# A change to a kernel

A Trainium2 kernel in Tile for eight cores. Each change is traced through the code before it is run; then its result is given, and at the end why.

## The inputs

From the reference program:

~~~python
D_MODEL = 1024
BATCH = 1
SEQ = 512
DEPTH = 2
N_MIXERS = 2
N_SSD = (DEPTH + 1) // 2
N_GMLP = DEPTH // 2
SSD_EXPAND = 2
SSD_INNER = SSD_EXPAND * D_MODEL
SSD_HEADDIM = 64
SSD_HEADS = SSD_INNER // SSD_HEADDIM
SSD_GROUPS = 8
SSD_STATE = 128
SSD_CONV_DIM = SSD_INNER + 2 * SSD_GROUPS * SSD_STATE
SSD_IN_DIM = 2 * SSD_INNER + 2 * SSD_GROUPS * SSD_STATE + SSD_HEADS
CONV_K = 4
CHUNK = 128
DT_MIN = 0.001
DT_MAX = 0.1
GMLP_INNER = 2 * D_MODEL
GMLP_GROUPS = 16
GMLP_GROUP_DIM = GMLP_INNER // GMLP_GROUPS
GMLP_CHUNK = 128
FFN_DIM = int(math.ceil((8 * D_MODEL / 3) / 256) * 256)
PLE_DIM = 256
RMS_EPS = 1e-6
LN_EPS = 1e-5
kernel_name = 'hybrid_ssd_gmlp_trunk'
_first_inputs = setup_float32
_narrow_inputs = setup_float32
~~~

The reference program's inputs, by name, type and shape, before any split over the cores:

~~~text
x: bfloat16 [1, 512, 1024]
p: bfloat16 [2, 1, 512, 256]
norm_mix: bfloat16 [2, 1024]
norm_ffn: bfloat16 [2, 1024]
ssd_w_in: bfloat16 [1, 1024, 6176]
ssd_conv_w: bfloat16 [1, 4, 4096]
ssd_conv_b: bfloat16 [1, 4096]
ssd_dt_bias: bfloat16 [1, 32]
ssd_a_log: bfloat16 [1, 32]
ssd_d: bfloat16 [1, 32]
ssd_norm_w: bfloat16 [1, 2048]
ssd_w_out: bfloat16 [1, 2048, 1024]
gmlp_w_in: bfloat16 [1, 1024, 4096]
gmlp_b_in: bfloat16 [1, 4096]
gmlp_ln_w: bfloat16 [1, 2048]
gmlp_ln_b: bfloat16 [1, 2048]
gmlp_w_s: bfloat16 [1, 16, 128, 128]
gmlp_b_s: bfloat16 [1, 16, 128]
gmlp_w_out: bfloat16 [1, 2048, 1024]
ffn_w_gate: bfloat16 [2, 1024, 2816]
ffn_w_up: bfloat16 [2, 1024, 2816]
ffn_w_down: bfloat16 [2, 2816, 1024]
ple_w_proj: bfloat16 [2, 256, 1024]
ple_norm: bfloat16 [2, 1024]
ple_gate_norm: bfloat16 [2, 1024]
ple_w_gate: bfloat16 [2, 1024, 1024]
final_norm: bfloat16 [1024]
~~~

## The kernel

This version passes the check below. Parts that the changes do not touch are left out, as marked.

~~~python
from concourse import mybir
import concourse.bass as bass
BF = mybir.dt.bfloat16
HF = mybir.dt.float16
F32 = mybir.dt.float32
ALU = mybir.AluOpType
ACT = mybir.ActivationFunctionType
AX = mybir.AxisListType
G = [list(range(8))]
W8 = ("core_a", "core_b", "hbm")
NP = 4
CP = 4 // NP
N = 128 * CP
NT = 16 * CP
BUFS = {"esq": 1, "ew": 1, "ot": 2, "rws": 1, "sqx": 1, "rwf": 1, "sg": 4, "g": 4, "gss": 4, "xd": 4, "wm": 4, "bt": 4, "xe": 3, "gs": 1, "cbm": 4, "gn": 4}
PART_TILES = ("a2s", "nsq", "nhw", "hns", "nrs", "mid", "hg", "pbase", "prb", "pth", "vv", "bst", "uu", "mv", "lrs", "vn", "gm", "dc")
ROW_TILES = ("esq", "ew", "rws", "rwf", "a2s", "nsq", "nhw", "nrs", "hns", "mid", "sg")
SSD_TILES = ("sqx", "rh", "dtv", "dtn", "cbm", "wm", "xd", "xe", "bt", "sd", "g", "y1", "gs", "gss", "gn")
HOP = {"PE": 0.2, "DVE": 0.13, "ACT": 0.13, "POOL": 0.13}
class Steps:
    def __init__(self):
        self.free = {"PE": 0.3, "DVE": 0.3, "ACT": 0.3, "POOL": 1.3, "DMA": 1.2}
        self.writes, self.live, self.done = {}, [], {}
        self.end, self.cols, self.filler, self.cur = 0.0, {}, None, None
        self.slots, self.held = {"a": [0.0] * 4, "t": [0.0] * 2, "s": [0.0] * 2}, {}
    def pe_rate(self, t):
        k = int((t + 8.6) / 3.4133)
        if self.cols.get(k - 1, 0) < 3060:
            return 1200.0
        return 2400.0 if self.cols.get(k - 2, 0) < 3060 else 1950.0
    def span(self, ap):
        dims = ap.ap
        width = dims[0][0] or 1
        lo = ap.offset % width if isinstance(ap.offset, int) else 0
        return lo, lo + sum((n - 1) * st for st, n in dims[1:]) + 1
    def ready(self, ap):
        lo, hi = self.span(ap)
        w = self.writes.get(ap.name, {})
        if (lo, hi) in w:
            return w[lo, hi]
        return max((t for (a, b), t in w.items() if a < hi and b > lo), default=0.0)
# ... lines 42 to 69 left out
    def alloc(self, tag, name, reads):
        if self.slots[tag]:
            self.slots[tag].remove(min(self.slots[tag]))
        self.held[name] = [tag, reads]
    def move(self, dst, src, nbytes, rate, lat, after=0.0):
        t = max(self.free["DMA"], after)
        if src is not None:
            t = max(t, self.ready(src) + 0.35)
            self.free["POOL"] = max(self.free["POOL"], self.ready(src)) + 0.1
        self.free["DMA"] = t + nbytes / rate
        self.end = max(self.end, self.free["DMA"] + lat)
        self.writes.setdefault(dst.name, {})[self.span(dst)] = self.free["DMA"] + lat
    def add(self, gen, prio, eng="PE", ready=0.0):
        self.live.append([gen, prio, ready, eng, None])
    def spawn(self, gen, eng, prio=0.5):
        self.add(gen, prio, eng, self.end)
    def fire(self, name, at=None):
        self.done[name] = self.end if at is None else at
    def start(self, th):
        t = max(th[2], self.free[th[3] if th[3] in self.free else "PE"])
        if th[3] not in self.free:
            for tag in th[3][2:]:
                t = max(t, min(self.slots[tag], default=1e9))
        return t
# ... lines 94 to 119 left out
    def __init__(self, steps, real, eng):
        self.steps, self.real, self.eng, self.last = steps, real, eng, None
    def __getattr__(self, op):
        f = getattr(self.real, op)
        def call(*a, **k):
            r = f(*a, **k)
            self.last = r
            if op in ("dma_start", "partition_id", "preload_act_table", "preload_act_table_set", "memset", "affine_select"):
                return r
            aps = [x for x in list(a) + [v for n, v in k.items() if n not in ("out", "accum_out")] if hasattr(x, "free_size")]
            outs = [k[n] for n in ("out", "accum_out") if n in k]
            if "out" not in k:
                outs, aps = [aps[0]] + outs, aps[1:]
            self.steps.note(self.eng, op, outs, aps)
            return r
# ... lines 135 to 151 left out
def kernel(tc, ins, outs):
    nc = tc.nc
    E = Steps()
    V, S, P, T = (Engine(E, r, e) for r, e in ((nc.vector, "DVE"), (nc.scalar, "ACT"), (nc.gpsimd, "POOL"), (nc.tensor, "PE")))
    out = outs[0]
    def dep(later, earlier):
        tc.add_manual_dep(
            later.ins,
            earlier.ins.name,
            mybir.DependencyInfo(mybir.DependencyClass.Sync, mybir.DependencyReason.DATA),
            reason="issue order",
        )
    with (
        tc.sbuf_pool(name="const", bufs=1) as cp,
        tc.sbuf_pool(name="common", bufs=3) as common,
        tc.psum_pool(name="ps", bufs=1) as ps,
    ):
        pools = [cp]
        late_cm = []
        tmp_cm = tc.sbuf_pool(name="tmp0", bufs=2)
        tmp0 = tmp_cm.__enter__()
        class wk:
            @staticmethod
            def tile(shape, dt, name):
                return (tmp0 if name in SSD_TILES else common if name in ROW_TILES else late_cm[1]).tile(shape, dt, name=name, bufs=BUFS.get(name, NP if name in PART_TILES else 2))
        early_cm = tc.sbuf_pool(name="early", bufs=1)
        ep = early_cm.__enter__()
        def ct(shape, dt=BF, name=None):
            return pools[-1].tile(shape, dt, name=name)
        def et(shape, dt=BF, name=None):
            return ep.tile(shape, dt, name=name)
        def pt(shape, dt=F32, tag="a", name="pa", reads=1):
            t = ps.tile(shape, dt, tag=tag, name=name, bufs={"a": 4, "t": 2, "s": 2}[tag])
            E.alloc(tag, t[:].name, reads)
            return t
        xr = et([128, 4, 1024], name="xr")
        xin = ins["x"][0].rearrange("(j p) d -> p j d", p=128)
# ... lines 189 to 195 left out
        def D(out, in_):
            r = nc.sync.dma_start(out=out, in_=in_)
            n = out.partition_size() * out.free_size() * 2
            run = in_.ap[-1][1] * 2
            E.move(out, None, n, 335e3 if run >= 512 else 180e3, 0.9, E.free["PE"] if E.live else 0.0)
            return r
# ... lines 202 to 251 left out
        V.memset(mhalf[:], -0.5)
        def rsqrt(dst, src):
            p, n = src.shape
            P.tensor_tensor(dst, src, mhalf[0:p, 0:n], ALU.pow)
        wg, wu, wd, wpg, wpp = [], [], [], [], []
        def load_ffn(l):
            g = ct([128, 8, 352], name=f"wg{l}")
            d1 = nc.sync.dma_start(out=g[:], in_=ins["ffn_w_gate"][l].rearrange("(k p) c -> p k c", p=128))
            u = ct([128, 8, 352], name=f"wu{l}")
            nc.sync.dma_start(out=u[:], in_=ins["ffn_w_up"][l].rearrange("(k p) c -> p k c", p=128))
            d = ct([128, 3, 1024], name=f"wd{l}")
            nc.sync.dma_start(out=d[:, 0:2, :], in_=ins["ffn_w_down"][l][0:256, :].rearrange("(k p) c -> p k c", p=128))
            nc.sync.dma_start(out=d[0:96, 2, :], in_=ins["ffn_w_down"][l][256:352, :])
            wg.append(g), wu.append(u), wd.append(d)
        def load_ple(l):
            pp = ct([128, 2, 1024], name=f"wpp{l}")
            nc.sync.dma_start(out=pp[:], in_=ins["ple_w_proj"][l].rearrange("(k p) c -> p k c", p=128))
            pg = ct([128, 8, 1024], name=f"wpg{l}")
            for q in range(2):
                nc.sync.dma_start(out=pg[:, 4 * q : 4 * q + 4, :], in_=ins["ple_w_gate"][l].rearrange("(k p) c -> p k c", p=128)[:, 4 * q : 4 * q + 4, :])
            wpp.append(pp), wpg.append(pg)
# ... lines 273 to 283 left out
        a2a_d, ag_d, st_d, fin_d = {}, {}, {}, {}
        shared = []
        for q in range(NP):
            for s in range(4):
                if s < 2:
                    a2a_d[s, q] = ct([128, 8, 8 * NT], HF if s == 0 else BF, name=f"a2a{s}_{q}")
                    ag_d[s, q] = ct([128, 8, 8, NT], HF, name=f"ag{s}_{q}")
                    shared += [a2a_d[s, q][:], ag_d[s, q][:]]
                else:
                    a2a_d[s, q], ag_d[s, q] = a2a_d[1, q], ag_d[s - 2, q]
            st_d[q] = ct([128, 8, 6 * CP], F32, name=f"st{q}")
            shared.append(st_d[q][:])
            for j in range(CP):
                fin_d[q, j] = ag_d[0, q][:].rearrange("p r o t -> p (r o t)").bitcast(BF)[:, 1024 * j : 1024 * j + 1024]
        with tc.collective(replica_groups=G, shared_outs=shared, sems=(8 + CP) * NP) as cc:
            sems = list(cc.sems)
            def send(dst, src, **kw):
                sem = sems.pop(0)
                n = dst.partition_size() * dst.free_size() * (4 if str(dst.dtype).endswith("32") else 2)
                E.move(dst, src, n, 360e3, 0.45)
                inc = cc.remote_dma_broadcast_einops(dst, src, remote_sem=sem, **kw)
                cc.wait_inc(sem, inc, acquire=[dst])
            pwm = pt([128, 256], F32, "s", "pss")
            for i in range(13):
                T.matmul(pwm[:], onesf[:], warm[:], start=True, stop=True)
            E.slots[E.held.pop(pwm[:].name)[0]].append(E.free["PE"])
            def start_fillers(tag):
                pw = pt([128, 256], F32, tag, "pss" if tag == "s" else "pt")
                def filler():
                    T.matmul(pw[:], onesf[:], warm[:], start=True, stop=True)
                E.filler = filler
# ... lines 315 to 328 left out
            nfin = vec[:, 56:64]
            def vecs(dst, src):
                n = dst.shape[1]
                pv = pt([128, n], BF, "t", "pt")
                T.transpose(pv[:], src[:], ident[0:n, 0:n])
                S.copy(dst[:], pv[:])
# ... lines 335 to 340 left out
            def x_stats(q):
                for j in (2 * q, 2 * q + 1):
                    sqx = wk.tile([128, 1024], BF, name="sqx")
                    S.activation(sqx[:], xr[:, j, :], ACT.Square, accum_out=ssx[:, j : j + 1])
            def x_half(q, ks):
                for k2 in ks:
                    px = pt([128, 2, 256], BF, "t", "pt", 2)
                    for kk in range(2):
                        k = 2 * k2 + kk
                        for jj in range(2):
                            T.transpose(px[:, kk, 128 * jj : 128 * jj + 128], xr[:, 2 * q + jj, 128 * k : 128 * k + 128], ident[:])
                    for kk in range(2):
                        k = 2 * k2 + kk
                        V.tensor_scalar(hnT[:, k, 256 * q : 256 * q + 256], px[:, kk, :], nmix[0][:, k : k + 1], None, ALU.mult)
            def x_rs(q):
                sl = slice(2 * q, 2 * q + 2)
                V.tensor_scalar(rsx[:, sl], ssx[:, sl], 1.0 / 1024, 1e-6, ALU.mult, ALU.add)
                rsqrt(rsx[:, sl], rsx[:, sl])
            def x_rsb(q):
                pb = pt([128, 256], F32, "s", "pss")
                for jj in range(2):
                    T.matmul(pb[:, 128 * jj : 128 * jj + 128], rsx[:, 2 * q + jj : 2 * q + jj + 1].to_broadcast((128, 128)), identf[:], start=True, stop=True)
                S.copy(rsb[:, 256 * q : 256 * q + 256], pb[:])
# ... lines 364 to 386 left out
            def decay_dt():
# ... lines 388 to 391 left out
                v = wk.tile([128, 4, 4], F32, name="dtv")
                na = wk.tile([128, 4, 4], F32, name="dtn")
# ... lines 394 to 399 left out
            def decay_da(v, na):
                V.scalar_tensor_tensor(dt[:], v[:], 0.0, na[:], ALU.max, ALU.add)
                V.tensor_tensor(dab[:], dt[:], bc4(aneg[:]), ALU.mult)
                pm = pt([128, 4, 12], F32, "s", "pss")
                for j in range(4):
                    for i, mt in enumerate((tri, stri, onesf)):
                        T.matmul(pm[:, j, 4 * i : 4 * i + 4], mt[:], dab[:, j, :], start=True, stop=True)
                S.activation(sm[:], pm[:], ACT.Exp)
            def decay_rh(j):
                rh = wk.tile([128, 4, 128], BF, name="rh")
                V.tensor_tensor(
                    rh[:],
                    tri[:].unsqueeze(1).to_broadcast((128, 4, 128)),
                    dab[:, j, :].unsqueeze(2).to_broadcast((128, 4, 128)),
                    ALU.mult,
                )
                return rh
            def decay_lm(j, rh):
                pl = pt([128, 512], F32, "s", "pss")
                T.matmul(pl[:], stri[:], rh[:], start=True, stop=True)
                S.activation(Lm[:, j, :], pl[:], ACT.Exp)
            def aneg_exp():
                S.activation(aneg[:], hv[:, 1, :], ACT.Exp)
            def aneg_neg():
                V.tensor_scalar(aneg[:], aneg[:], -1.0, None, ALU.mult)
# ... lines 425 to 445 left out
            def in_xbc(q, c):
                t0, N = 256 * q, 256
                w = (wx[:, :, 0:128], wx[:, :, 128:256], wb[:], wc[:])[c]
                pp = pt([128, N])
                for k in range(8):
                    T.matmul(pp[:], w[:, k, :], hnT[:, k, t0 : t0 + N], start=k == 0, stop=k == 7)
                return pp
            def pre_evac(q, c, pp):
                V.tensor_tensor(pre[:, c, 3 + 256 * q : 259 + 256 * q], pp[:], rsb[:, 256 * q : 256 * q + 256], ALU.mult)
# ... lines 455 to 459 left out
                def tail():
                    S.activation(xbc[:, c, t0 : t0 + N], pp[:], ACT.Silu, bias=vec1[:, 16 + c : 17 + c])
                    convs[q] += 1
                    if convs[q] == 4:
                        E.fire(f"conv{q}")
                    return
                    yield
                E.spawn(tail(), "ACT")
            convs = [0, 0]
            def in_z(j):
                pp = pt([128, 256])
                for k in range(8):
                    T.matmul(pp[:], hnT[:, k, 128 * j : 128 * j + 128], wz[:, k, :], start=k == 0, stop=k == 7)
                def tail():
                    S.activation(sz[:, j, :], pp[:], ACT.Silu, scale=rsx[:, j : j + 1])
                    E.fire(f"z{j}")
                    return
                    yield
                E.spawn(tail(), "ACT")
# ... lines 479 to 482 left out
            def state_chain():
                for j in range(3):
# ... lines 485 to 494 left out
                    if j < 2:
                        yield "POOL"
                        sd = wk.tile([128, 256], F32, name="sd")
                        P.tensor_tensor(h4(sd[:]), h4(st[:, j + 1, :]), hb(sm[:, j + 1, 8:12]), ALU.mult)
            def ssd_chunk(j):
                yield ("PEt", f"conv{j // 2}")
                cs = slice(128 * j, 128 * j + 128)
                B, C = xbc[:, 2, cs], xbc[:, 3, cs]
# ... lines 503 to 508 left out
                bts[j] = bt = wk.tile([128, 128], BF, name="bt")
                S.copy(bt[:], ptk[:, 256:384])
                yield ("DVE", 0)
                xd = wk.tile([128, 256], BF, name="xd")
                V.tensor_tensor(h4(xd[:]), h4(ptk[:, 0:256]), hb(dt[:, j, :]), ALU.mult)
                cbm = wk.tile([128, 128], BF, name="cbm")
                V.tensor_tensor(cbm[:], pcb, tri[:], ALU.mult)
                yield ("POOL", 0.45)
                if j < 3:
                    xes[j] = xe = wk.tile([128, 256], BF, name="xe")
# ... lines 519 to 521 left out
                wm = wk.tile([128, 4, 128], BF, name="wm")
# ... lines 523 to 532 left out
                g = wk.tile([128, 256], F32, name="g")
                if j > 0:
                    y1 = wk.tile([128, 256], F32, name="y1")
# ... lines 536 to 541 left out
                gs = wk.tile([128, 256], BF, name="gs")
                ss = wk.tile([128, 1], F32, name="gss")
# ... lines 544 to 549 left out
                gn = wk.tile([128, 256], HF, name="gn")
                V.tensor_scalar(gn[:], g[:], ss[:], None, ALU.mult)
                yield "PEt"
                pg = pt([128, 2, 128], HF, "t", "pt", 2)
                for m in range(2):
                    T.transpose(pg[:, m, :], gn[:, 128 * m : 128 * m + 128], identh[:])
                yield "ACT"
                S.activation(yT[:, 0, cs], pg[:, 0, :], ACT.Copy, scale=vec1[:, 20:21])
                yield ("DVE", 0)
                V.tensor_scalar(yT[:, 1, cs], pg[:, 1, :], vec1[:, 21:22], None, ALU.mult)
                E.fire(f"y{j}")
            def partial_send(s, q, rows, movs, prio):
                src = wk.tile([128, 8, 8, NT], HF if s == 0 else BF, "a2s")
                per = 512 // N
                left = [8 // per]
                def evac(o2, pp):
                    dst = src[:, :, per * o2 : per * o2 + per, :].rearrange("p s o t -> p o s t")
                    sv = pp[:].rearrange("p o (s t) -> p o s t", t=NT)
                    if o2 % 2:
                        S.copy(dst, sv)
                    else:
                        V.tensor_copy(dst, sv)
                    left[0] -= 1
                    if not left[0]:
                        E.fire(f"a2s{s}{q}")
                    return
                    yield
                for o2 in range(8 // per):
                    if o2:
                        yield ("PEa", 0)
                    pp = pt([128, per, N])
                    for oo in range(per):
                        if oo:
                            yield ("PE", 0)
                        o = per * o2 + oo
                        for i, (w, mv) in enumerate(zip(rows, movs)):
                            T.matmul(pp[:, oo, :], w[:, 128 * o : 128 * o + 128], mv, start=i == 0, stop=i == len(movs) - 1)
                    E.spawn(evac(o2, pp), "ACT" if o2 % 2 else "DVE")
                yield ("POOL", f"a2s{s}{q}")
                send(a2a_d[s, q][:], src[:].rearrange("p s o t -> p s (o t)"), rearrange="R p S f -> S p R f")
                E.cur[1] = prio
                E.fire(f"sent{s}{q}", E.free["POOL"])
            def rows_of(q):
                return h[:, :, NT * q : NT * q + NT]
            def reduce_rows(s, q):
                yield "PEa"
                pp = pt([128, 8, NT])
                for r in range(8):
                    T.matmul(pp[:].rearrange("p o t -> p (o t)"), ident[:], a2a_d[s, q][:, r, :], start=r == 0, stop=r == 7)
                yield "DVE"
                hr = rows_of(q)
                V.tensor_tensor(hr, hr, pp[:], ALU.add)
            def square_rows(q):
                sq = wk.tile([128, 8, NT], BF, name="nsq")
                S.activation(sq[:], rows_of(q), ACT.Square)
                return sq
            def spread(rs, nt):
                pb = pt([128, nt], F32, "s", "pss")
                T.matmul(pb[:], rs[:].to_broadcast((nt, 128)), identf[0:nt, 0:nt], start=True, stop=True)
                return pb
            def norm_rs(nt, sq, up=1.0):
                yield "PEs"
                pn = pt([nt, 1], F32, "s", "pss")
                for o in range(8):
                    T.matmul(pn[:], sq[:, o, :], onesf[:, 0:1], start=o == 0, stop=o == 7)
                yield "DVE"
                rs = wk.tile([nt, 1], F32, name="nrs")
                V.tensor_scalar(rs[:], pn[:], 1.0 / 1024 / up**2, 1e-6 / up**2, ALU.mult, ALU.add)
                yield "POOL"
                rsqrt(rs[:], rs[:])
                return rs
            def norm_send(s, q, w):
                yield "ACT"
                sq = square_rows(q)
                yield ("DVE", 0)
                hr = rows_of(q)
                hw = wk.tile([128, 8, NT], F32, name="nhw")
                V.tensor_tensor(hw[:], hr, w.unsqueeze(2).to_broadcast((128, 8, NT)), ALU.mult)
                rs = yield from norm_rs(NT, sq)
                yield "PEs"
                pb = spread(rs, NT)
                yield "DVE"
                hn = wk.tile([128, 8, NT], HF, name="hns")
                V.tensor_tensor(hn[:], hw[:], pb[:].unsqueeze(1).to_broadcast((128, 8, NT)), ALU.mult)
                yield "POOL"
                send(ag_d[s, q][:].rearrange("p r o t -> p r (o t)"), hn[:].rearrange("p o t -> p (o t)"), repeat="R p f -> S p R f")
                E.cur[1] = 2 + s + q / 10
            def ffn(l, s_in, s_out, q):
                d = ag_d[s_in, q]
                mid = wk.tile([128, 3, N], BF, name="mid")
                def gate(t, M, pp):
                    sg = wk.tile([128, N], F32, name="sg")
                    S.activation(sg[:M, :], pp[:M, :], ACT.Silu)
                    yield ("DVE", f"up{l}{q}{t}")
                    V.tensor_tensor(mid[:M, t, :], sg[:M, :], ups[t][:M, :], ALU.mult)
                    E.fire(f"mid{l}{q}{t}")
                ups = []
                for t in range(3):
                    M = 128 if t < 2 else 96
                    for i, w in enumerate((wg[l], wu[l])):
                        yield "PEa" if t == i == 0 else ("PEa", 0)
                        pp = pt([128, N])
                        for k in range(8):
                            T.matmul(pp[:M, :], w[:, k, 128 * t : 128 * t + M], d[:, :, k, :], start=k == 0, stop=k == 7)
                            if k == 3:
                                yield ("PE", 0)
                        if i == 0:
                            E.spawn(gate(t, M, pp), "ACT")
                        else:
                            ups.append(pp)
                            E.fire(f"up{l}{q}{t}")
                rows = [wd[l][:, 0, :], wd[l][:, 1, :], wd[l][0:96, 2, :]]
                movs = [mid[:, 0, :], mid[:, 1, :], mid[0:96, 2, :]]
                yield ("PEa", f"mid{l}{q}2")
                yield from partial_send(s_out, q, rows, movs, q / 10)
            eh = ct([128, 2, 8, 64], F32, name="eh")
            def ple_embed(l):
# ... lines 667 to 671 left out
                sq = wk.tile([128, 8, 64], BF, name="esq")
                S.activation(sq[:], pe[:], ACT.Square)
                yield ("DVE", 0.6)
                ew = wk.tile([128, 8, 64], F32, name="ew")
                V.scalar_tensor_tensor(ew[:], pe[:], 0.5, nple[l].unsqueeze(2).to_broadcast((128, 8, 64)), ALU.mult, ALU.mult)
                rs = yield from norm_rs(64, sq)
                yield "PEs"
                pb = spread(rs, 64)
                yield "DVE"
                V.tensor_tensor(eh[:, l, :, :], ew[:], pb[:].unsqueeze(1).to_broadcast((128, 8, 64)), ALU.mult)
                E.fire(f"embed{l}")
            def ple(l, q):
                hr = rows_of(q)
                e = eh[:, l, :, NT * q : NT * q + NT]
                yield ("DVE", f"embed{l}")
                hg = wk.tile([128, 8, NT], HF, name="hg")
                V.scalar_tensor_tensor(hg[:], hr, 1.0 / 16, nplg[l].unsqueeze(2).to_broadcast((128, 8, NT)), ALU.mult, ALU.mult)
                base = wk.tile([128, 8, NT], F32, name="pbase")
                rb = wk.tile([128, NT], F32, name="prb")
                def side():
                    sq = square_rows(q)
                    rs = yield from norm_rs(NT, sq)
                    yield "PEs"
                    pb = spread(rs, NT)
                    yield "DVE"
                    V.tensor_copy(rb[:], pb[:])
                    E.fire(f"rb{l}{q}")
                    yield "POOL"
                    P.tensor_tensor(base[:], hr, e, ALU.add)
                    E.fire(f"base{l}{q}")
                E.add(side(), q / 10 - 0.05, "ACT", E.cur[2])
                yield "PEa"
                pp = pt([128, 8, NT])
                for o in range(8):
                    for k in range(8):
                        T.matmul(pp[:, o, :], wpg[l][:, k, 128 * o : 128 * o + 128], hg[:, k, :], start=k == 0, stop=k == 7)
                    if o == 3:
                        yield ("PE", 0)
                yield ("DVE", f"rb{l}{q}")
                th = wk.tile([128, 8, NT], F32, name="pth")
                V.tensor_tensor(th[:], pp[:], rb[:].unsqueeze(1).to_broadcast((128, 8, NT)), ALU.mult)
                yield "ACT"
                S.activation(th[:], th[:], ACT.Tanh, scale=8.0)
                yield ("DVE", f"base{l}{q}")
                V.tensor_tensor(th[:], th[:], e, ALU.mult)
                V.tensor_tensor(hr, base[:], th[:], ALU.add)
            wsT = ct([128, 2, 128], name="wsT")
            Cg = ct([128, 2, 128], F32, name="Cg")
            def gmlp_setup():
                yield "PEt"
                pw = pt([128, 2, 128], BF, "t", "pt")
                for g in range(2):
                    T.transpose(pw[:, g, :], wsn[:, g, :], ident[:])
# ... lines 725 to 731 left out
                rws = wk.tile([1, 2, 2, 128], BF, name="rws")
                rwf = wk.tile([1, 2, 128], F32, name="rwf")
                V.tensor_copy(rwf[:], prs[0:1, :, :])
                yield "DVE"
                V.tensor_copy(rws[:, 0, :, :], rwf[:])
                yield "DVE"
                V.tensor_tensor(rws[:, 1, :, :], rwf[:], rws[:, 0, :, :], ALU.subtract)
                yield "PEs"
                pc = pt([128, 2, 128], F32, "s", "pss")
                for g in range(2):
                    gs = slice(128 * g, 128 * g + 128)
                    T.matmul(pc[:, g, :], lnbr[:, gs], rws[:, 0, g, :], start=True, stop=False)
                    T.matmul(pc[:, g, :], lnbr[:, gs], rws[:, 1, g, :], start=False, stop=False)
                    T.matmul(pc[:, g, :], onesf[0:1, :], bsr[:, g, :], start=False, stop=True)
                yield "DVE"
                V.tensor_copy(Cg[:], pc[:])
            def gmlp(q):
                d = ag_d[1, q]
                wgi, wgo = gw
                vv = wk.tile([128, CP, 256], F32, name="vv")
                bst = wk.tile([128, CP, 6], F32, name="bst")
                uu = wk.tile([128, 2, N], BF, name="uu")
                def gather(jj):
                    dc = wk.tile([128, 8, 128], HF, name="dc")
                    V.tensor_copy(dc[:].rearrange("p k (r i) -> p k r i", i=16), d[:, :, :, 16 * jj : 16 * jj + 16].rearrange("p r k i -> p k r i"))
                    return dc
                left = [CP]
                def v_tail(jj, pp):
                    S.activation(vv[:, jj, :], pp[:], ACT.Gelu)
                    yield "DVE"
                    V.bn_stats(bst[:, jj, :], vv[:, jj, :])
                    left[0] -= 1
                    if not left[0]:
                        yield "POOL"
                        send(st_d[q][:], bst[:].rearrange("p j s -> p (j s)"), repeat="R p f -> S p R f")
                        E.fire(f"stats{q}")
                def v_part(jj, dc):
                    pp = pt([128, 256])
                    for k in range(8):
                        T.matmul(pp[:], dc[:, k, :], wgi[:, k, 256:512], start=k == 0, stop=False)
                        if k == 3:
                            yield ("PE", 0)
                    T.matmul(pp[:], onesf[0:1, :], bvv[:], start=False, stop=True)
                    E.spawn(v_tail(jj, pp), "ACT")
                def u_tail(g, pu):
                    S.activation(
                        uu[:, g, :].rearrange("p (j r i) -> p r j i", j=CP, i=16),
                        pu[:].rearrange("p (r j i) -> p r j i", j=CP, i=16),
                        ACT.Gelu,
                        bias=vec[:, 64 + g : 65 + g],
                    )
                    E.fire(f"uu{q}{g}")
                    return
                    yield
                def u_part(g):
                    pu = pt([128, N])
                    for k in range(8):
                        T.matmul(pu[:], wgi[:, k, 128 * g : 128 * g + 128], d[:, :, k, :], start=k == 0, stop=k == 7)
                        if k == 3:
                            yield ("PE", 0)
                    E.spawn(u_tail(g, pu), "ACT")
                yield "DVE"
                dcs = [gather(jj) for jj in range(CP)]
                yield ("PEa", 0)
                yield from u_part(0)
                for jj in range(CP):
                    yield ("PEa", 0.3)
                    yield from v_part(jj, dcs[jj])
                yield ("PEa", 0)
                yield from u_part(1)
                E.cur[1] = q / 10
                yield ("DVE", f"stats{q}")
                mv = wk.tile([128, CP, 2], F32, name="mv")
                rs = wk.tile([128, CP], F32, name="lrs")
                vn = wk.tile([128, CP, 256], BF, name="vn")
                agg = wk.tile([128, CP, 8, 6], F32, name="agg")
                V.tensor_copy(agg[:], st_d[q][:].rearrange("p r (j s) -> p j r s", s=6))
                for jj in range(CP):
                    V.bn_aggr(mv[:, jj, :], agg[:, jj, :, :].rearrange("p r s -> p (r s)"))
                V.tensor_scalar(rs[:], mv[:, :, 1], 1e-5, None, ALU.add)
                yield "POOL"
                rsqrt(rs[:], rs[:])
                yield "DVE"
                for jj in range(CP):
                    V.tensor_scalar(vn[:, jj, :], vv[:, jj, :], mv[:, jj, 0:1], rs[:, jj : jj + 1], ALU.subtract, ALU.mult)
                gm = wk.tile([128, 2, N], BF, name="gm")
                left2 = [2]
                def m_tail(g, pm):
                    m1 = wk.tile([128, CP, 128], F32, name="m1")
                    V.scalar_tensor_tensor(m1[:], pm[:], vec[:, 66 + g : 67 + g], Cg[:, g, :].unsqueeze(1).to_broadcast((128, CP, 128)), ALU.mult, ALU.add)
                    yield ("DVE", f"uu{q}{g}")
                    V.tensor_tensor(gm[:, g, :], m1[:].rearrange("p j t -> p (j t)"), uu[:, g, :], ALU.mult)
                    left2[0] -= 1
                    if not left2[0]:
                        E.fire(f"gm{q}")
                for g in range(2):
                    yield "PEa" if g == 0 else ("PEa", 0)
                    pm = pt([128, CP, 128])
                    for jj in range(CP):
                        T.matmul(pm[:, jj, :], vn[:, jj, 128 * g : 128 * g + 128], wsT[:, g, :], start=True, stop=True)
                    E.spawn(m_tail(g, pm), "DVE")
                yield ("PEa", f"gm{q}")
                movs = [gm[:, g, :].rearrange("p (j r i) -> p r j i", j=CP, i=16) for g in range(2)]
                yield from partial_send(2, q, [wgo[:, g, :] for g in range(2)], movs, q / 10)
            def final_rows(q):
                hr = rows_of(q)
                yield "DVE"
                hw = wk.tile([128, 8, NT], HF, name="hg")
                V.scalar_tensor_tensor(hw[:], hr, 1.0 / 64, nfin.unsqueeze(2).to_broadcast((128, 8, NT)), ALU.mult, ALU.mult)
                pf = []
                def turn():
                    for i in range(2):
                        if i:
                            yield ("PEa", 0)
                        pf.append(pt([NT, 512]))
                        for o in range(4):
                            T.matmul(pf[i][:, 128 * o : 128 * o + 128], hw[:, 4 * i + o, :], identh[:], start=True, stop=True)
                    E.fire(f"pf{q}")
                E.spawn(turn(), "PEa", q / 10)
                yield ("ACT", 0)
                sq = square_rows(q)
                rs = yield from norm_rs(NT, sq, 64.0)
                yield ("DVE", f"pf{q}")
                ot = wk.tile([NT, 1024], BF, name="ot")
                V.tensor_scalar(ot[:, 0:512], pf[0][:], rs[:], None, ALU.mult)
                yield ("ACT", 0)
                S.activation(ot[:, 512:1024], pf[1][:], ACT.Copy, scale=rs[:])
                yield "POOL" if q == NP - 1 else ("POOL", f"sent3{q + 1}")
                for j in range(CP):
                    send(fin_d[q, j], ot[16 * j : 16 * j + 16, :], repeat="R p f -> S (R p) f")
                for j in range(CP):
                    c = CP * q + j
                    D(out=out[0, 128 * c : 128 * c + 128, :], in_=fin_d[q, j])
            def front():
                x_stats(0)
                aneg_exp()
                x_half(0, (0, 1, 2, 3))
                x_rs(0)
                p0 = [in_xbc(0, 0)]
                x_stats(1)
                x_half(1, (0, 1, 2))
                x_rs(1)
                aneg_neg()
                x_half(1, (3,))
                x_rsb(0)
                vecs(vec1, vr1)
                conv_setup()
                v, na = decay_dt()
                p0.append(in_xbc(0, 1))
                pre_evac(0, 0, p0[0])
                x_rsb(1)
                decay_da(v, na)
                p0.append(in_xbc(0, 2))
                rh = [decay_rh(0), decay_rh(1)]
                pre_evac(0, 1, p0[1])
                decay_lm(0, rh[0])
                p0.append(in_xbc(0, 3))
                decay_lm(1, rh[1])
                pre_evac(0, 2, p0[2])
                rh = [decay_rh(2), decay_rh(3)]
                p1 = [in_xbc(1, 0)]
                decay_lm(2, rh[0])
                pre_evac(0, 3, p0[3])
                decay_lm(3, rh[1])
                S.preload_act_table(ACT.Silu)
                p1.append(in_xbc(1, 1))
                pre_evac(1, 0, p1[0])
                p1.append(in_xbc(1, 2))
                pre_evac(1, 1, p1[1])
                for c in (2, 3, 0, 1):
                    conv(0, c)
                    yield ("PEa", 0)
                start_fillers("s")
                p1.append(in_xbc(1, 3))
                yield "DVE"
                pre_evac(1, 2, p1[2])
                pre_evac(1, 3, p1[3])
                for j in range(2):
                    yield ("PEa", 0)
                    in_z(j)
                for c in (2, 3, 0, 1):
                    yield ("PEa", 0)
                    conv(1, c)
                for j in (2, 3):
                    yield ("PEa", 0)
                    in_z(j)
            left = list(range(NP))
            def part(q):
                for j in range(CP * q, CP * q + CP):
                    yield ("PEa", f"y{j}")
                movs = [yT[:, m, N * q : N * q + N].rearrange("p (j r i) -> p r j i", j=CP, i=16) for m in range(2)]
                yield from partial_send(0, q, [wo[:, m, :] for m in range(2)], movs, q / 10)
                left.remove(q)
                if not left:
                    switch()
                yield ("PE", "own")
                yield from reduce_rows(0, q)
                yield from norm_send(0, q, nffn[0])
                yield from ffn(0, 0, 1, q)
                yield ("PE", "late")
                yield from reduce_rows(1, q)
                yield from ple(0, q)
                yield from norm_send(1, q, nmix[1])
                yield from gmlp(q)
                yield from reduce_rows(2, q)
                yield from norm_send(2, q, nffn[1])
                yield from ffn(1, 2, 3, q)
                E.cur[1] = 4.5 + q / 10 if q < NP - 1 else 0.1
                yield from reduce_rows(3, q)
                yield from ple(1, q)
                yield from final_rows(q)
            def switch():
                early_cm.__exit__(None, None, None)
                tmp_cm.__exit__(None, None, None)
                late_cm.append(tc.sbuf_pool(name="late", bufs=1, reuse_waits="tile"))
                pools.append(late_cm[0].__enter__())
                late_cm.append(pools[-1])
                E.fire("late", E.free["PE"])
                E.add(load_thread(), -2, "PE", E.end)
            def load_thread():
# ... lines 952 to 962 left out
                jobs = []
                def piece(t, src, step, c=slice(None)):
                    for k in range(0, t.shape[1], step):
                        jobs.append((t[:, k : k + step, c], src[:, k : k + step, :]))
# ... lines 967 to 1005 left out
~~~

## The check

Each version is built for the chip and then run in the instruction-level simulator with its race detector on. The run must end, and the outputs must be finite and agree with the reference within bounds. A version can fail by a data race, a semaphore race, a deadlock, NaN or inf, wrong values, a read of memory that it has not written, or a refusal by the build. The simulator fills memory that was never written with NaN and refuses most reads of bytes that still belong to an earlier tile. Tile gives a tile its slot at its first write; tiles of one tag take their slots in the order in which the code first writes them, while other ready work may be reordered; a deadlock over slots is found when the kernel is built.

## Change 1, to the kernel above

~~~diff
--- before.py
+++ after.py
@@ -8,14 +8,14 @@
 AX = mybir.AxisListType
 G = [list(range(8))]
 W8 = ("core_a", "core_b", "hbm")
-NP = 4
-CP = 4 // NP
-N = 128 * CP
-NT = 16 * CP
-BUFS = {"esq": 1, "ew": 1, "ot": 2, "rws": 1, "sqx": 1, "rwf": 1, "sg": 4, "g": 4, "gss": 4, "xd": 4, "wm": 4, "bt": 4, "xe": 3, "gs": 1, "cbm": 4, "gn": 4}
-PART_TILES = ("a2s", "nsq", "nhw", "hns", "nrs", "mid", "hg", "pbase", "prb", "pth", "vv", "bst", "uu", "mv", "lrs", "vn", "gm", "dc")
+CHUNKS = (1, 2, 1)
+NP = len(CHUNKS)
+BUFS = {"esq": 1, "ew": 1, "rws": 1, "sqx": 1, "rwf": 1, "sg": 2, "m1": 2, "g": 4, "gss": 4, "xd": 4, "wm": 4, "bt": 4, "xe": 3, "gs": 1, "cbm": 4, "gn": 4}
+PART_TILES = ("a2s", "nsq", "nhw", "hns", "nrs", "mid", "sg", "hg", "pbase", "prb", "pth", "vv", "bst", "uu", "mv", "lrs", "vn", "gm", "m1", "agg", "ot", "dc")
 ROW_TILES = ("esq", "ew", "rws", "rwf", "a2s", "nsq", "nhw", "nrs", "hns", "mid", "sg")
 SSD_TILES = ("sqx", "rh", "dtv", "dtn", "cbm", "wm", "xd", "xe", "bt", "sd", "g", "y1", "gs", "gss", "gn")
+def dims(q):
+    return CHUNKS[q], 128 * CHUNKS[q], 16 * CHUNKS[q], sum(CHUNKS[:q])
 HOP = {"PE": 0.2, "DVE": 0.13, "ACT": 0.13, "POOL": 0.13}
 class Steps:
     def __init__(self):
@@ -173,7 +173,11 @@
         class wk:
             @staticmethod
             def tile(shape, dt, name):
-                return (tmp0 if name in SSD_TILES else common if name in ROW_TILES else late_cm[1]).tile(shape, dt, name=name, bufs=BUFS.get(name, NP if name in PART_TILES else 2))
+                if name == "nrs4":
+                    return common.tile(shape, dt, name=name, bufs=1)
+                base = name[:-1] if name[:-1] in PART_TILES else name
+                bufs = BUFS.get(name, 2) if base == name else CHUNKS.count(int(name[-1])) * BUFS.get(base, 1)
+                return (tmp0 if name in SSD_TILES else common if base in ROW_TILES else late_cm[1]).tile(shape, dt, name=name, bufs=bufs)
         early_cm = tc.sbuf_pool(name="early", bufs=1)
         ep = early_cm.__enter__()
         def ct(shape, dt=BF, name=None):
@@ -284,6 +288,7 @@
         a2a_d, ag_d, st_d, fin_d = {}, {}, {}, {}
         shared = []
         for q in range(NP):
+            CP, N, NT, c0 = dims(q)
             for s in range(4):
                 if s < 2:
                     a2a_d[s, q] = ct([128, 8, 8 * NT], HF if s == 0 else BF, name=f"a2a{s}_{q}")
@@ -295,7 +300,7 @@
             shared.append(st_d[q][:])
             for j in range(CP):
                 fin_d[q, j] = ag_d[0, q][:].rearrange("p r o t -> p (r o t)").bitcast(BF)[:, 1024 * j : 1024 * j + 1024]
-        with tc.collective(replica_groups=G, shared_outs=shared, sems=(8 + CP) * NP) as cc:
+        with tc.collective(replica_groups=G, shared_outs=shared, sems=8 * NP + 4) as cc:
             sems = list(cc.sems)
             def send(dst, src, **kw):
                 sem = sems.pop(0)
@@ -559,7 +564,8 @@
                 V.tensor_scalar(yT[:, 1, cs], pg[:, 1, :], vec1[:, 21:22], None, ALU.mult)
                 E.fire(f"y{j}")
             def partial_send(s, q, rows, movs, prio):
-                src = wk.tile([128, 8, 8, NT], HF if s == 0 else BF, "a2s")
+                CP, N, NT, c0 = dims(q)
+                src = wk.tile([128, 8, 8, NT], HF if s == 0 else BF, f"a2s{CP}")
                 per = 512 // N
                 left = [8 // per]
                 def evac(o2, pp):
@@ -590,8 +596,10 @@
                 E.cur[1] = prio
                 E.fire(f"sent{s}{q}", E.free["POOL"])
             def rows_of(q):
-                return h[:, :, NT * q : NT * q + NT]
+                CP, N, NT, c0 = dims(q)
+                return h[:, :, 16 * c0 : 16 * c0 + NT]
             def reduce_rows(s, q):
+                CP, N, NT, c0 = dims(q)
                 yield "PEa"
                 pp = pt([128, 8, NT])
                 for r in range(8):
@@ -600,7 +608,8 @@
                 hr = rows_of(q)
                 V.tensor_tensor(hr, hr, pp[:], ALU.add)
             def square_rows(q):
-                sq = wk.tile([128, 8, NT], BF, name="nsq")
+                CP, N, NT, c0 = dims(q)
+                sq = wk.tile([128, 8, NT], BF, name=f"nsq{CP}")
                 S.activation(sq[:], rows_of(q), ACT.Square)
                 return sq
             def spread(rs, nt):
@@ -613,32 +622,34 @@
                 for o in range(8):
                     T.matmul(pn[:], sq[:, o, :], onesf[:, 0:1], start=o == 0, stop=o == 7)
                 yield "DVE"
-                rs = wk.tile([nt, 1], F32, name="nrs")
+                rs = wk.tile([nt, 1], F32, name="nrs4" if nt == 64 else f"nrs{nt // 16}")
                 V.tensor_scalar(rs[:], pn[:], 1.0 / 1024 / up**2, 1e-6 / up**2, ALU.mult, ALU.add)
                 yield "POOL"
                 rsqrt(rs[:], rs[:])
                 return rs
             def norm_send(s, q, w):
+                CP, N, NT, c0 = dims(q)
                 yield "ACT"
                 sq = square_rows(q)
                 yield ("DVE", 0)
                 hr = rows_of(q)
-                hw = wk.tile([128, 8, NT], F32, name="nhw")
+                hw = wk.tile([128, 8, NT], F32, name=f"nhw{CP}")
                 V.tensor_tensor(hw[:], hr, w.unsqueeze(2).to_broadcast((128, 8, NT)), ALU.mult)
                 rs = yield from norm_rs(NT, sq)
                 yield "PEs"
                 pb = spread(rs, NT)
                 yield "DVE"
-                hn = wk.tile([128, 8, NT], HF, name="hns")
+                hn = wk.tile([128, 8, NT], HF, name=f"hns{CP}")
                 V.tensor_tensor(hn[:], hw[:], pb[:].unsqueeze(1).to_broadcast((128, 8, NT)), ALU.mult)
                 yield "POOL"
                 send(ag_d[s, q][:].rearrange("p r o t -> p r (o t)"), hn[:].rearrange("p o t -> p (o t)"), repeat="R p f -> S p R f")
                 E.cur[1] = 2 + s + q / 10
             def ffn(l, s_in, s_out, q):
+                CP, N, NT, c0 = dims(q)
                 d = ag_d[s_in, q]
-                mid = wk.tile([128, 3, N], BF, name="mid")
+                mid = wk.tile([128, 3, N], BF, name=f"mid{CP}")
                 def gate(t, M, pp):
-                    sg = wk.tile([128, N], F32, name="sg")
+                    sg = wk.tile([128, N], F32, name=f"sg{CP}")
                     S.activation(sg[:M, :], pp[:M, :], ACT.Silu)
                     yield ("DVE", f"up{l}{q}{t}")
                     V.tensor_tensor(mid[:M, t, :], sg[:M, :], ups[t][:M, :], ALU.mult)
@@ -681,13 +692,14 @@
                 V.tensor_tensor(eh[:, l, :, :], ew[:], pb[:].unsqueeze(1).to_broadcast((128, 8, 64)), ALU.mult)
                 E.fire(f"embed{l}")
             def ple(l, q):
+                CP, N, NT, c0 = dims(q)
                 hr = rows_of(q)
-                e = eh[:, l, :, NT * q : NT * q + NT]
+                e = eh[:, l, :, 16 * c0 : 16 * c0 + NT]
                 yield ("DVE", f"embed{l}")
-                hg = wk.tile([128, 8, NT], HF, name="hg")
+                hg = wk.tile([128, 8, NT], HF, name=f"hg{CP}")
                 V.scalar_tensor_tensor(hg[:], hr, 1.0 / 16, nplg[l].unsqueeze(2).to_broadcast((128, 8, NT)), ALU.mult, ALU.mult)
-                base = wk.tile([128, 8, NT], F32, name="pbase")
-                rb = wk.tile([128, NT], F32, name="prb")
+                base = wk.tile([128, 8, NT], F32, name=f"pbase{CP}")
+                rb = wk.tile([128, NT], F32, name=f"prb{CP}")
                 def side():
                     sq = square_rows(q)
                     rs = yield from norm_rs(NT, sq)
@@ -708,7 +720,7 @@
                     if o == 3:
                         yield ("PE", 0)
                 yield ("DVE", f"rb{l}{q}")
-                th = wk.tile([128, 8, NT], F32, name="pth")
+                th = wk.tile([128, 8, NT], F32, name=f"pth{CP}")
                 V.tensor_tensor(th[:], pp[:], rb[:].unsqueeze(1).to_broadcast((128, 8, NT)), ALU.mult)
                 yield "ACT"
                 S.activation(th[:], th[:], ACT.Tanh, scale=8.0)
@@ -746,13 +758,14 @@
                 yield "DVE"
                 V.tensor_copy(Cg[:], pc[:])
             def gmlp(q):
+                CP, N, NT, c0 = dims(q)
                 d = ag_d[1, q]
                 wgi, wgo = gw
-                vv = wk.tile([128, CP, 256], F32, name="vv")
-                bst = wk.tile([128, CP, 6], F32, name="bst")
-                uu = wk.tile([128, 2, N], BF, name="uu")
+                vv = wk.tile([128, CP, 256], F32, name=f"vv{CP}")
+                bst = wk.tile([128, CP, 6], F32, name=f"bst{CP}")
+                uu = wk.tile([128, 2, N], BF, name=f"uu{CP}")
                 def gather(jj):
-                    dc = wk.tile([128, 8, 128], HF, name="dc")
+                    dc = wk.tile([128, 8, 128], HF, name=f"dc{CP}")
                     V.tensor_copy(dc[:].rearrange("p k (r i) -> p k r i", i=16), d[:, :, :, 16 * jj : 16 * jj + 16].rearrange("p r k i -> p k r i"))
                     return dc
                 left = [CP]
@@ -801,10 +814,10 @@
                 yield from u_part(1)
                 E.cur[1] = q / 10
                 yield ("DVE", f"stats{q}")
-                mv = wk.tile([128, CP, 2], F32, name="mv")
-                rs = wk.tile([128, CP], F32, name="lrs")
-                vn = wk.tile([128, CP, 256], BF, name="vn")
-                agg = wk.tile([128, CP, 8, 6], F32, name="agg")
+                mv = wk.tile([128, CP, 2], F32, name=f"mv{CP}")
+                rs = wk.tile([128, CP], F32, name=f"lrs{CP}")
+                vn = wk.tile([128, CP, 256], BF, name=f"vn{CP}")
+                agg = wk.tile([128, CP, 8, 6], F32, name=f"agg{CP}")
                 V.tensor_copy(agg[:], st_d[q][:].rearrange("p r (j s) -> p j r s", s=6))
                 for jj in range(CP):
                     V.bn_aggr(mv[:, jj, :], agg[:, jj, :, :].rearrange("p r s -> p (r s)"))
@@ -814,10 +827,10 @@
                 yield "DVE"
                 for jj in range(CP):
                     V.tensor_scalar(vn[:, jj, :], vv[:, jj, :], mv[:, jj, 0:1], rs[:, jj : jj + 1], ALU.subtract, ALU.mult)
-                gm = wk.tile([128, 2, N], BF, name="gm")
+                gm = wk.tile([128, 2, N], BF, name=f"gm{CP}")
                 left2 = [2]
                 def m_tail(g, pm):
-                    m1 = wk.tile([128, CP, 128], F32, name="m1")
+                    m1 = wk.tile([128, CP, 128], F32, name=f"m1{CP}")
                     V.scalar_tensor_tensor(m1[:], pm[:], vec[:, 66 + g : 67 + g], Cg[:, g, :].unsqueeze(1).to_broadcast((128, CP, 128)), ALU.mult, ALU.add)
                     yield ("DVE", f"uu{q}{g}")
                     V.tensor_tensor(gm[:, g, :], m1[:].rearrange("p j t -> p (j t)"), uu[:, g, :], ALU.mult)
@@ -834,9 +847,10 @@
                 movs = [gm[:, g, :].rearrange("p (j r i) -> p r j i", j=CP, i=16) for g in range(2)]
                 yield from partial_send(2, q, [wgo[:, g, :] for g in range(2)], movs, q / 10)
             def final_rows(q):
+                CP, N, NT, c0 = dims(q)
                 hr = rows_of(q)
                 yield "DVE"
-                hw = wk.tile([128, 8, NT], HF, name="hg")
+                hw = wk.tile([128, 8, NT], HF, name=f"hg{CP}")
                 V.scalar_tensor_tensor(hw[:], hr, 1.0 / 64, nfin.unsqueeze(2).to_broadcast((128, 8, NT)), ALU.mult, ALU.mult)
                 pf = []
                 def turn():
@@ -852,7 +866,7 @@
                 sq = square_rows(q)
                 rs = yield from norm_rs(NT, sq, 64.0)
                 yield ("DVE", f"pf{q}")
-                ot = wk.tile([NT, 1024], BF, name="ot")
+                ot = wk.tile([NT, 1024], BF, name=f"ot{CP}")
                 V.tensor_scalar(ot[:, 0:512], pf[0][:], rs[:], None, ALU.mult)
                 yield ("ACT", 0)
                 S.activation(ot[:, 512:1024], pf[1][:], ACT.Copy, scale=rs[:])
@@ -860,7 +874,7 @@
                 for j in range(CP):
                     send(fin_d[q, j], ot[16 * j : 16 * j + 16, :], repeat="R p f -> S (R p) f")
                 for j in range(CP):
-                    c = CP * q + j
+                    c = c0 + j
                     D(out=out[0, 128 * c : 128 * c + 128, :], in_=fin_d[q, j])
             def front():
                 x_stats(0)
@@ -917,9 +931,10 @@
                     in_z(j)
             left = list(range(NP))
             def part(q):
-                for j in range(CP * q, CP * q + CP):
+                CP, N, NT, c0 = dims(q)
+                for j in range(c0, c0 + CP):
                     yield ("PEa", f"y{j}")
-                movs = [yT[:, m, N * q : N * q + N].rearrange("p (j r i) -> p r j i", j=CP, i=16) for m in range(2)]
+                movs = [yT[:, m, 128 * c0 : 128 * c0 + N].rearrange("p (j r i) -> p r j i", j=CP, i=16) for m in range(2)]
                 yield from partial_send(0, q, [wo[:, m, :] for m in range(2)], movs, q / 10)
                 left.remove(q)
                 if not left:
~~~

### Trace

1. Hunks in order.
- Constants: `CHUNKS = (1, 2, 1)`, NP 3; module CP, N, NT go; BUFS and PART_TILES are edited; `dims(q)` is new.
- `wk.tile`: a tag carries a chunk digit; bufs = `CHUNKS.count(digit) * BUFS.get(base, 1)`; `nrs4` is single.
- Shared buffers: sized per q. Semaphores: `8 * NP + 4`.
- partial_send, rows_of, reduce_rows, square_rows, norm_rs, norm_send, ffn, ple, gmlp, final_rows, part: local dims, suffixed tags, offsets from c0.

2. Dims. q=0: (1,128,16,0). q=1: (2,256,32,1). q=2: (1,128,16,3). Columns 0-127, 128-383, 384-511 cover yT; rows 0-15, 16-47, 48-63 cover h and eh. Does the local `dims` in `Steps.span` clash? It is a function local, so no. The loop over shared buffers makes CP, N, NT locals of `kernel`, ending at 1, 128, 16. Those are the old values, so an unseen closure that still reads those names gets what it got before.

3. Tag parsing. `m11` strips to `m1`, which is in PART_TILES: 2*2=4 slots. `m12`: 2. `sg1`: 4, `sg2`: 2. `a2s2`: 1. Can an unsuffixed name be mistaken? `gss`, `gs`, `y1`, `rws`, `esq` strip to `gs`, `g`, `y`, `rw`, `es`, none in the tuple. `nrs4` is caught first. `base in ROW_TILES` keeps a2s, nsq, nhw, nrs, hns, mid, sg in `common`, which exists before `switch()`. The others are first used by ple or later, behind `("PE", "late")`.

4. Semaphores. Each part sends a2a four times, ag three times, st once: 8. Finals: 1+2+1=4. Total 3*8+4=28, equal to `8 * NP + 4`. Each send pops its own, so no two sends of a core share one.

5. Part 1 in partial_send. per = 512//256 = 2, left = 4, o2 = 0..3. `pt([128, 2, 256])` is 2048 bytes, one bank. Each o is a complete group with `start=i == 0` before the next begins; a later start clears written-bits of the bank but not finished data, as the Trainium skill's PSUM page says. Four evacs bring left to 0, firing `a2s{s}1` once. movs "p r j i" has free dims 8,2,16: 256 columns ordered (r, j, i), and sv splits (s t) with t=32=(j i). The destination rank and row agree.

6. Other shapes for q=1. reduce_rows: a2a slice [128,256], pp 1024 bytes. ffn: `d[:, :, k, :]` is 8x32=256 columns, in order (r t), and mid keeps that order into partial_send. ple pp 1024 bytes. `spread` with nt=32: identf[0:32,0:32]. `pf` [32,512] is one bank. gmlp: uu is written (j r i) from (r j i); pm is [128,2,128], 1024 bytes; m1 flattened as (j t) meets uu; the final movs undo it to r, j, i. agg takes "p r (j s) -> p j r s", 2x8x6, from 12 values per rank. `mhalf[0:p, 0:n]` with n=2 for lrs: x_rs already uses two columns with 128 partitions. Operands stay at three free dims, and POOL gets only SBUF operands. Orders match.

7. Final rows of part 1. ag_d[0,1] has 8*8*32=2048 two-byte elements; fin_d[1,0] takes 0:1024 and fin_d[1,1] takes 1024:2048. `ot[16:32, :]` is a DMA source, not a compute operand, inside a [32,1024] tile. c = c0+j gives 1, 2; q=2 gives 3; q=0 gives 0. All output rows are written. The event `sent3{q+1}` exists for q=0 and 1; q=2 waits on none.

8. Remote reuse. May a peer write fin_d while this core still reads ag_d[0,q] in `ffn(1, 2, 3, q)`? The peer's final send follows its `reduce_rows(3, q)`, which needs this core's s=3 partial, which follows that ffn's matmuls. s=2 partials into a2a_d[1,q] follow stats from every core, sent after their own reduce_rows(1,q). s=3 partials follow every core's s=2 gather. The chain is per q, so unequal chunks leave it intact.

9. Slots. Question: `dcs = [gather(jj) for jj in range(CP)]` for q=1 makes two tiles of `dc2`, while bufs = CHUNKS.count(2)*BUFS.get("dc",1) = 1. The second copy on DVE needs the first tile's release, and that reader, `T.matmul(pp[:], dc[:, k, :]` of v_part(0), is written later. Is there a cycle? v_part(0) needs dc 0, wgi, bvv and a PSUM "a" slot. The earlier "a" tile of this part is pu, read by u_tail on ACT without dc 1. Other parts' "a" tiles are emptied by evac, gate, adds and other evacuations that do not read dc 1 either. If such an evacuation sits after the second copy on DVE in the code, a strict queue order would close the loop: copy waits for v_part(0), v_part(0) for the PSUM slot, the slot for the DVE evacuation. But a blocked first write lets other ready work go ahead, so the evacuation may be placed before it. Data dependencies alone have no cycle: v_part(0), release, copy 1, v_part(1). This costs overlap; it does not lose data, since the release covers all accessors.

10. Other single slots of part 1. sg2 has two slots for three gates: the third Silu waits for the multiplication of t=0, which needs only up 0, already ahead on PE. nsq2 and nrs2: ple's side uses them, and the main thread passes `rb{l}{q}` before norm_send or final_rows takes the next. hg2: ple's matmuls precede final_rows. mid2, a2s2: the next ffn or send comes after a round trip. m12: two for g=0,1. Tags with digit 1 have one slot (sg and m1: two) for each of the parts 0 and 2. These close as ordinary serial reuse.

11. `nrs4` has one slot for both embeddings. If they interleaved, the second pn could hold an "s" bank while the first spread wants one, and a filler may hold the other. embed_thread is left out, so whether the two calls run in turn is not printed; no verdict rests there.

12. Space per partition. a2s, nsq, nhw, hns, mid, hg, vv keep their bytes (counts 2x1+1x2=4). sg: 4*512=2048 to 4*512+2*1024=4096, +2048. m1: 1024 to 4*512+2*1024=4096, +3072. ot: 4096 to 2*2048+2048=6144, +2048. dc: 8192 to 6144, -2048. agg: 384 to 768. About +5.5 KB over two pools, before padding of small tags. The total cannot be formed, because early, tmp and weight tiles are partly unseen.

13. Weighing. Indices, semaphores and shapes close. The riskiest new access is the second `dc2` copy into a single slot; it is closed by v_part(0) reading only dc 0 and by reordering around a blocked first write. Remaining risks are a slot deadlock there, then SBUF space. The forecast is a pass, with moderate confidence.

Verdict before the run: it passes the check (chance of passing: 72 in 100).

### Result

The version deadlocked.

~~~text
concourse.bass_interp.DeadlockException: Deadlock detected!
Tile dc2_1782 (needed by I-1783, InstTensorCopy from kernel.py::125) is waiting for a slot of tag 'dc2' (without tag= or offset=, a tile's tag is its name) of pool 'late' (bufs=1); all of that tag's slots are held by dc2_1780.
If the tiles on a line above must be live at the same time, raise bufs= for their tag or give some of them another tag.
Core 0, ins I-1794, InstTensorTensor from kernel.py::125 deadlocked waiting for instruction I-1783, InstTensorCopy from kernel.py::125 to start in instruction I-1794
Core 0, ins I-1806, InstTensorScalarPtr from kernel.py::125 deadlocked waiting for instruction I-1794, InstTensorTensor from kernel.py::125 to start in instruction I-1806
Core 0, ins I-1838, InstRemoteDMABroadcastHostgenTriggerAnt from kernel.py::309 deadlocked waiting for instruction I-1819, InstBNStats from kernel.py::125 to complete in instruction I-1838
Core 0, ins I-1838, InstRemoteDMABroadcastHostgenTriggerAnt from kernel.py::309 deadlocked waiting for instruction I-1820, InstTensorTensor from kernel.py::125 to start in instruction I-1838
Core 0, ins I-1839, InstRemoteWaitInc from kernel.py::310 deadlocked waiting for instruction I-1838, InstRemoteDMABroadcastHostgenTriggerAnt from kernel.py::309 to complete in instruction I-1839
Core 0, 
~~~

## Trying a fix

The message names dc2_1782, first written by the TensorCopy I-1783, while the only slot of 'dc2' (bufs=1, pool 'late') is held by dc2_1780. In `gmlp(1)`, CP is 2, and `dcs = [gather(jj) for jj in range(CP)]` issues both copies before `v_part(0, dcs[0])`, the reader that frees the first. The suffix `dc{CP}` gives `CHUNKS.count(2) * 1` = 1 slot. I-1794 waits for I-1783 to start and I-1806 for I-1794: later work stands behind the copy, and step 9 wrongly counted on it going ahead. The rest of the loop likely runs through a PSUM evacuation; the message is cut. Both tiles need slots. The kernel gathers 1 + 2 + 1 = 4 tiles of equal size, so one tag with four slots suits. Other part tags hold no CP tiles at once.

~~~diff
--- before.py
+++ after.py
@@ -11,5 +11,5 @@
 CHUNKS = (1, 2, 1)
 NP = len(CHUNKS)
-BUFS = {"esq": 1, "ew": 1, "rws": 1, "sqx": 1, "rwf": 1, "sg": 2, "m1": 2, "g": 4, "gss": 4, "xd": 4, "wm": 4, "bt": 4, "xe": 3, "gs": 1, "cbm": 4, "gn": 4}
+BUFS = {"esq": 1, "ew": 1, "rws": 1, "sqx": 1, "rwf": 1, "sg": 2, "m1": 2, "dc": 4, "g": 4, "gss": 4, "xd": 4, "wm": 4, "bt": 4, "xe": 3, "gs": 1, "cbm": 4, "gn": 4}
 PART_TILES = ("a2s", "nsq", "nhw", "hns", "nrs", "mid", "sg", "hg", "pbase", "prb", "pth", "vv", "bst", "uu", "mv", "lrs", "vn", "gm", "m1", "agg", "ot", "dc")
 ROW_TILES = ("esq", "ew", "rws", "rwf", "a2s", "nsq", "nhw", "nrs", "hns", "mid", "sg")
@@ -766,5 +766,5 @@
                 uu = wk.tile([128, 2, N], BF, name=f"uu{CP}")
                 def gather(jj):
-                    dc = wk.tile([128, 8, 128], HF, name=f"dc{CP}")
+                    dc = wk.tile([128, 8, 128], HF, name="dc")
                     V.tensor_copy(dc[:].rearrange("p k (r i) -> p k r i", i=16), d[:, :, :, 16 * jj : 16 * jj + 16].rearrange("p r k i -> p k r i"))
                     return dc
~~~

The name `dc` strips to `d`, so `wk.tile` takes `BUFS` and gives four slots in 'late'. All four gathers get their own slot and no copy waits for a release. The tag takes 8192 bytes, as in the passing kernel, 2048 above the failing version. The space total is partly unseen. `sg2`, with two slots for three gates, might hide a second loop, though its multiplications need only earlier work. A pass is likely. Chance of passing: 82 in 100.

The patched version passed the check.

The pass confirms that four `dc` slots remove the deadlock; the patched version was not run on a chip. The patch cures the fault for the check. It gives up the per-width `dc` tag and 2048 bytes. "Other part tags hold no CP tiles at once" is false: `m12` can hold two, one per `g`, in two slots, and `sg2` can hold two, one per gate, in its two slots. That a PSUM evacuation closes the loop remains a guess.

## Why change 1 failed

When more tiles of a tag are first written before the first one's last reader is emitted than the tag has slots, the build is safe only if the last reader of at least one of the tiles that hold the slots (with one slot, the first tile) needs nothing that stays behind the blocked first write. Work later in the same engine's order may stay behind it. The start waits in the message show that here it did. Before the change these lines were protected by CP = 1, one gather per part, and NP = 4 slots.

On a chip. The build stops while the instructions are being ordered, so no program exists and nothing reaches a chip.

The trace in hindsight. Step 9 reached the right place: the one-slot count, the two copies and even a possible closing loop through the PSUM slot, which the printed lines neither show nor rule out. It then dismissed the loop with "a blocked first write lets other ready work go ahead". That work may be reordered does not mean that it will be, and "Data dependencies alone have no cycle" leaves out the order of instructions on one engine.

The printed code gave grounds to keep the suspicion open. Both copies precede `yield ("PEa", 0)` and `u_part(0)`, so other threads can put DVE evacuations behind the second copy before `v_part(0)` is emitted. Step 13 then repeated the same closure as the verdict.

The byte sums of step 12 recount correctly for the failing version: 2048 + 3072 + 2048 - 2048 + 384 = 5504. The patched version adds 2048 to that and still passes. The single `nrs4` slot of step 11 and the `sg2` slots of step 10 stand unchanged in it.

To carry over. When a change makes one part write several tiles of a tag before their first reader is emitted, count the tiles live together and compare with the tag's slots. If the slots are too few, show that no reader whose release is awaited depends on work behind the blocked write, or add slots. Do not close a shortage by counting on the scheduler to move later work of the same engine past the blocked write.
